# Two-layer MLA/SWA encoder kernel in raw Bass: memory-load semaphores, PSUM bank plan order, and weight-split prefetch points on ACT, DVE and PE

A Trainium2 kernel in raw Bass, reviewed for correctness before it was run.

## The reference

~~~python
import math
import jax, jax.numpy as jnp
from jax import lax
import numpy as np
D_MODEL = 1024
BATCH = 1
SEQ = 512
DEPTH = 2
DEC_BATCH = 1
DEC_SEQ = 512
PAST_LEN = 128
N_MEM = 256
MEM_HEADS = 4
MEM_HEAD_DIM = 128
MEM_WIDTH = MEM_HEADS * MEM_HEAD_DIM
MLA_HEADS = 8
MLA_Q_RANK = 384
MLA_KV_RANK = 256
MLA_NOPE = 128
MLA_ROPE = 64
MLA_V = 128
MLA_QK = MLA_NOPE + MLA_ROPE
ROPE_THETA = 10000.0
SWA_HEADS = 16
SWA_KV_HEADS = 2
SWA_HEAD_DIM = 64
SWA_GROUP = SWA_HEADS // SWA_KV_HEADS
WINDOW = 128
BLOCK = 128
MIX_WIDTH = 1024
BRANCH_WIDTH = MIX_WIDTH + MEM_WIDTH
EPS = 1e-6
NEG = -1e30
N_A = (DEPTH + 1) // 2
N_B = DEPTH // 2
IN_A = MLA_Q_RANK + MLA_KV_RANK + MLA_ROPE + MEM_WIDTH + BRANCH_WIDTH
SPLIT_A = (MLA_Q_RANK, MLA_Q_RANK + MLA_KV_RANK, MLA_Q_RANK + MLA_KV_RANK + MLA_ROPE,
           MLA_Q_RANK + MLA_KV_RANK + MLA_ROPE + MEM_WIDTH)
SWA_Q_W = SWA_HEADS * SWA_HEAD_DIM
SWA_KV_W = SWA_KV_HEADS * SWA_HEAD_DIM
IN_B = SWA_Q_W + 2 * SWA_KV_W + MEM_WIDTH + BRANCH_WIDTH
SPLIT_B = (SWA_Q_W, SWA_Q_W + SWA_KV_W, SWA_Q_W + 2 * SWA_KV_W, SWA_Q_W + 2 * SWA_KV_W + MEM_WIDTH)
kernel_name = 'hybrid_mla_swa_memory_encoder'
def rmsnorm(x, g):
    x32 = x.astype(jnp.float32)
    y = x32 * lax.rsqrt(jnp.mean(x32 * x32, axis=-1, keepdims=True) + EPS)
    return (y * g.astype(jnp.float32)).astype(x.dtype)
def rope_tables(seq):
    inv = 1.0 / (ROPE_THETA ** (jnp.arange(0, MLA_ROPE, 2, dtype=jnp.float32) / MLA_ROPE))
    ang = jnp.arange(seq, dtype=jnp.float32)[:, None] * inv[None, :]
    return jnp.cos(ang), jnp.sin(ang)
def apply_rope(x, cos, sin):
    half = x.shape[-1] // 2
    x1, x2 = x[..., :half], x[..., half:]
    c = cos.astype(x.dtype)
    s = sin.astype(x.dtype)
    return jnp.concatenate([x1 * c - x2 * s, x2 * c + x1 * s], axis=-1)
def alibi_slopes(n):
    return 2.0 ** (-8.0 * jnp.arange(1, n + 1, dtype=jnp.float32) / n)
def mla_mixer(c_q, c_kv, k_r, q_a_norm, w_q_b, kv_a_norm, w_kv_b, q_norm, k_norm):
    B, S, _ = c_q.shape
    q = (rmsnorm(c_q, q_a_norm) @ w_q_b).reshape(B, S, MLA_HEADS, MLA_QK)
    kv = (rmsnorm(c_kv, kv_a_norm) @ w_kv_b).reshape(B, S, MLA_HEADS, MLA_NOPE + MLA_V)
    k_nope, v = kv[..., :MLA_NOPE], kv[..., MLA_NOPE:]
    k = jnp.concatenate([k_nope, jnp.broadcast_to(k_r[:, :, None, :], (B, S, MLA_HEADS, MLA_ROPE))], axis=-1)
    q = rmsnorm(q, q_norm)
    k = rmsnorm(k, k_norm)
    cos, sin = rope_tables(S)
    cos, sin = cos[None, :, None, :], sin[None, :, None, :]
    q = jnp.concatenate([q[..., :MLA_NOPE], apply_rope(q[..., MLA_NOPE:], cos, sin)], axis=-1)
    k = jnp.concatenate([k[..., :MLA_NOPE], apply_rope(k[..., MLA_NOPE:], cos, sin)], axis=-1)
    nq = S // BLOCK
    qb = q.reshape(B, nq, BLOCK, MLA_HEADS, MLA_QK).transpose(1, 0, 2, 3, 4)
    scale = MLA_QK ** -0.5
    def attend(q_blk):
        s = jnp.einsum('bqhd,bkhd->bhqk', q_blk, k).astype(jnp.float32) * scale
        p = jax.nn.softmax(s, axis=-1).astype(v.dtype)
        return jnp.einsum('bhqk,bkhd->bqhd', p, v)
    o = lax.map(attend, qb)
    return o.transpose(1, 0, 2, 3, 4).reshape(B, S, MLA_HEADS * MLA_V)
def swa_mixer(q, k, v, q_norm, k_norm, sink):
    B, S, _ = q.shape
    q = rmsnorm(q.reshape(B, S, SWA_HEADS, SWA_HEAD_DIM), q_norm)
    k = rmsnorm(k.reshape(B, S, SWA_KV_HEADS, SWA_HEAD_DIM), k_norm)
    v = v.reshape(B, S, SWA_KV_HEADS, SWA_HEAD_DIM)
    nq = S // BLOCK
    pad = ((0, 0), (BLOCK, BLOCK), (0, 0), (0, 0))
    kp = jnp.pad(k, pad)
    vp = jnp.pad(v, pad)
    qb = q.reshape(B, nq, BLOCK, SWA_KV_HEADS, SWA_GROUP, SWA_HEAD_DIM).transpose(1, 0, 2, 3, 4, 5)
    slopes = alibi_slopes(SWA_HEADS).reshape(SWA_KV_HEADS, SWA_GROUP)[None, :, :, None, None]
    sink_l = sink.astype(jnp.float32).reshape(SWA_KV_HEADS, SWA_GROUP)[None, :, :, None, None]
    rel = jnp.arange(3 * BLOCK)[None, :] - BLOCK - jnp.arange(BLOCK)[:, None]
    dist = jnp.abs(rel).astype(jnp.float32)
    in_window = jnp.abs(rel) <= WINDOW
    scale = SWA_HEAD_DIM ** -0.5
    def attend(args):
        i, q_blk = args
        start = i * BLOCK
        k_blk = lax.dynamic_slice_in_dim(kp, start, 3 * BLOCK, axis=1)
        v_blk = lax.dynamic_slice_in_dim(vp, start, 3 * BLOCK, axis=1)
        key_pos = start - BLOCK + jnp.arange(3 * BLOCK)
        valid = in_window & ((key_pos >= 0) & (key_pos < S))[None, :]
        s = jnp.einsum('bqkgd,bjkd->bkgqj', q_blk, k_blk).astype(jnp.float32) * scale
        s = jnp.where(valid, s - slopes * dist, NEG)
        sk = jnp.broadcast_to(sink_l, s.shape[:-1] + (1,))
        p = jax.nn.softmax(jnp.concatenate([s, sk], axis=-1), axis=-1)[..., :-1]
        return jnp.einsum('bkgqj,bjkd->bqkgd', p.astype(v_blk.dtype), v_blk)
    o = lax.map(attend, (jnp.arange(nq), qb))
    return o.transpose(1, 0, 2, 3, 4, 5).reshape(B, S, SWA_Q_W)
def memory_attention(q, mem, mem_norm, w_mem_kv, q_norm, k_norm):
    B, S, _ = q.shape
    q = rmsnorm(q.reshape(B, S, MEM_HEADS, MEM_HEAD_DIM), q_norm)
    kv = rmsnorm(mem, mem_norm) @ w_mem_kv
    k = rmsnorm(kv[..., :MEM_WIDTH].reshape(B, N_MEM, MEM_HEADS, MEM_HEAD_DIM), k_norm)
    v = kv[..., MEM_WIDTH:].reshape(B, N_MEM, MEM_HEADS, MEM_HEAD_DIM)
    s = jnp.einsum('bshd,bnhd->bhsn', q, k).astype(jnp.float32) * (MEM_HEAD_DIM ** -0.5)
    p = jax.nn.softmax(s, axis=-1).astype(v.dtype)
    return jnp.einsum('bhsn,bnhd->bshd', p, v).reshape(B, S, MEM_WIDTH)
def trunk(x, mem, p):
    for i in range(DEPTH):
        h = rmsnorm(x, p['norm_in'][i])
        j = i // 2
        if i % 2 == 0:
            z = h @ p['a_w_in'][j]
            c_q, c_kv, k_r, q_mem, gate = jnp.split(z, SPLIT_A, axis=-1)
            mix = mla_mixer(c_q, c_kv, k_r, p['a_q_a_norm'][j], p['a_w_q_b'][j],
                            p['a_kv_a_norm'][j], p['a_w_kv_b'][j], p['a_q_norm'][j], p['a_k_norm'][j])
        else:
            z = h @ p['b_w_in'][j]
            q, k, v, q_mem, gate = jnp.split(z, SPLIT_B, axis=-1)
            mix = swa_mixer(q, k, v, p['b_q_norm'][j], p['b_k_norm'][j], p['b_sink'][j])
        mem_o = memory_attention(q_mem, mem, p['mem_norm'][i], p['w_mem_kv'][i],
                                 p['mem_q_norm'][i], p['mem_k_norm'][i])
        branch = jnp.concatenate([mix, mem_o], axis=-1) * jax.nn.silu(gate)
        x = x + branch @ p['w_out'][i]
    return x
def setup_inputs(seed: int = 0) -> dict:
    key = jax.random.key(seed)
    ks = jax.random.split(key, 24)
    f32 = jnp.float32
    def nrm(k, shape, scale):
        return jax.random.normal(k, shape, f32) * scale
    def gain(k, shape):
        return 1.0 + 0.02 * jax.random.normal(k, shape, f32)
    return {
        'x_prompt': nrm(ks[0], (BATCH, SEQ, D_MODEL), 1.0),
        'x_sample': nrm(ks[1], (DEC_BATCH, DEC_SEQ, D_MODEL), 1.0),
        'mem_prompt': nrm(ks[2], (BATCH, N_MEM, D_MODEL), 1.0),
        'mem_sample': nrm(ks[3], (DEC_BATCH, N_MEM, D_MODEL), 1.0),
        'norm_in': gain(ks[4], (DEPTH, D_MODEL)),
        'w_out': nrm(ks[5], (DEPTH, BRANCH_WIDTH, D_MODEL), BRANCH_WIDTH ** -0.5),
        'mem_norm': gain(ks[6], (DEPTH, D_MODEL)),
        'w_mem_kv': nrm(ks[7], (DEPTH, D_MODEL, 2 * MEM_WIDTH), D_MODEL ** -0.5),
        'mem_q_norm': gain(ks[8], (DEPTH, MEM_HEAD_DIM)),
        'mem_k_norm': gain(ks[9], (DEPTH, MEM_HEAD_DIM)),
        'a_w_in': nrm(ks[10], (N_A, D_MODEL, IN_A), D_MODEL ** -0.5),
        'a_q_a_norm': gain(ks[11], (N_A, MLA_Q_RANK)),
        'a_w_q_b': nrm(ks[12], (N_A, MLA_Q_RANK, MLA_HEADS * MLA_QK), MLA_Q_RANK ** -0.5),
        'a_kv_a_norm': gain(ks[13], (N_A, MLA_KV_RANK)),
        'a_w_kv_b': nrm(ks[14], (N_A, MLA_KV_RANK, MLA_HEADS * (MLA_NOPE + MLA_V)), MLA_KV_RANK ** -0.5),
        'a_q_norm': gain(ks[15], (N_A, MLA_QK)),
        'a_k_norm': gain(ks[16], (N_A, MLA_QK)),
        'b_w_in': nrm(ks[17], (N_B, D_MODEL, IN_B), D_MODEL ** -0.5),
        'b_q_norm': gain(ks[18], (N_B, SWA_HEAD_DIM)),
        'b_k_norm': gain(ks[19], (N_B, SWA_HEAD_DIM)),
        'b_sink': nrm(ks[20], (N_B, SWA_HEADS), 0.5),
    }
def reference(x_prompt, x_sample, mem_prompt, mem_sample, norm_in, w_out, mem_norm, w_mem_kv,
              mem_q_norm, mem_k_norm, a_w_in, a_q_a_norm, a_w_q_b, a_kv_a_norm, a_w_kv_b,
              a_q_norm, a_k_norm, b_w_in, b_q_norm, b_k_norm, b_sink):
    p = {
        'norm_in': norm_in, 'w_out': w_out, 'mem_norm': mem_norm, 'w_mem_kv': w_mem_kv,
        'mem_q_norm': mem_q_norm, 'mem_k_norm': mem_k_norm,
        'a_w_in': a_w_in, 'a_q_a_norm': a_q_a_norm, 'a_w_q_b': a_w_q_b, 'a_kv_a_norm': a_kv_a_norm,
        'a_w_kv_b': a_w_kv_b, 'a_q_norm': a_q_norm, 'a_k_norm': a_k_norm,
        'b_w_in': b_w_in, 'b_q_norm': b_q_norm, 'b_k_norm': b_k_norm, 'b_sink': b_sink,
    }
    y_prompt = trunk(x_prompt, mem_prompt, p)
    y_sample = trunk(x_sample, mem_sample, p)
    return (y_prompt, y_sample)
_drawn_inputs = setup_inputs
def setup_inputs(seed=0):
    import zlib
    import numpy as np
    out = dict(_drawn_inputs(seed))
    spreads = {}
    factors = {'norm_in': 8.0,
     'mem_norm': 8.0,
     'mem_q_norm': 8.0,
     'mem_k_norm': 8.0,
     'a_q_a_norm': 8.0,
     'a_kv_a_norm': 8.0,
     'a_q_norm': 8.0,
     'a_k_norm': 8.0,
     'b_q_norm': 8.0,
     'b_k_norm': 8.0,
     'b_sink': 8.0}
    for name, (base, spread) in spreads.items():
        noise = np.random.default_rng([zlib.crc32(name.encode()), seed]).standard_normal(out[name].shape)
        drawn = base * np.exp(spread * noise) if base else spread * noise
        out[name] = __import__('jax').numpy.asarray(drawn.astype(out[name].dtype))
    for name, factor in factors.items():
        out[name] = (out[name] * factor).astype(out[name].dtype)
    return out
~~~

## The kernel before

This version failed with a semaphore race:

~~~text
SemaphoreRace: Activation (I-722) waits for semaphore $130 mem_loaded >= 16, which can be met by SP (I-172) (incremented it to 16) and also by SP (I-177) (incremented it to 32): on hardware the wait may pass after either.
~~~

Parts that the change does not touch are left out, as marked.

~~~python
import numpy as np
import concourse.bass as bass
from concourse import mybir
from concourse.alu_op_type import AluOpType as ALU
from contextlib import ExitStack
fp32 = mybir.dt.float32
fp32r = mybir.dt.float32r
ACT = mybir.ActivationFunctionType
AX = mybir.AxisListType.X
P = 128
GROUPS = 2
T = 512
NT = T // P
D = 1024
KD = D // P
NMEM = 256
NM = NMEM // P
MH, MD = 4, 128
MW = MH * MD
QR, KVR, RO = 384, 256, 64
HA, NOPE, VD = 8, 128, 128
QK = NOPE + RO
HB, KVB, HD = 16, 2, 64
MIX = 1024
BR = MIX + MW
KB = BR // P
CH = 512
EPS = 1e-6
PAIRS = HA // 2
GAINS = ["in0", "in1", "mem0", "mem1", "mq0", "mq1", "mk0", "mk1", "qa", "kva", "qn", "kn", "bq", "bk"]
GAIN_W = [KD, KD, KD, KD, 1, 1, 1, 1, QR // P, KVR // P, 1, 1, 1, 1]
GAIN_AT = {n: sum(GAIN_W[:i]) for i, n in enumerate(GAINS)}
NGAIN = sum(GAIN_W)
BANKS = 8
NARROW = 256
GATE0 = (QR + KVR + RO + MW, (HB + 2 * KVB) * HD + MW)
FILL = {"mem_q": 2, "mem_first": 2, "mem_s": 2, "mem_pt": 1,
        "a_c": 6, "a_first_q": 2, "a_first_kv": 2, "a_first_t": 4, "a_gates": 2,
        "a_t": 2, "a_s0": 1, "a_q": 0, "a_pt0": 1, "a_s1": 1, "a_kv": 1, "a_pt1": 2, "a_last": 2,
        "b_first": 4, "b_s": 1, "b_pt": 1}
B_BARE = (6, 7)
def plan():
    uses, tiles, chunks, steps = {}, [], {}, []
    order, held, nth = list(range(BANKS)), set(), [0] * BANKS
    def take(names, hold=False):
        for name in names:
            b = next(b for b in order if b not in held)
            order.remove(b)
            order.append(b)
# ... lines 50 to 53 left out
    def tile(tensor, idx, k, c0, width, lo, last, is_last):
        chunks.setdefault(last, []).append(len(tiles))
        tiles.append((tensor, idx, k, c0, width, lo, last if is_last else None))
    def chunk(names, tensor, idx, ks, c0, width, lo="dve"):
        take(names)
        for k in ks:
# ... lines 60 to 62 left out
    def narrow(l, phase):
# ... lines 64 to 70 left out
        for names, tensor, idx, ks, c0 in spec:
            for k in ks:
# ... lines 73 to 78 left out
                yield
    def fill(stream, n):
        for _ in range(n):
            next(stream)
    for l in range(2):
        name = "ab"[l]
        take([("memT", l, j) for j in range(KD // 2)])
        chunk([("memV", l, j) for j in range(NM)], "mem", l, range(KD), MW, MW)
        take([("xT", l, k) for k in range(KD)])
        chunk([("memK", l, j) for j in range(NM)], "mem", l, range(KD), 0, MW)
        chunk(tokens("qmem", l), name, 0, range(KD), GATE0[l] - MW, MW)
        take([("memKT", l, j) for j in range(MH // 2)])
        chunk([("gate", l, 8 + j) for j in range(4)], name, 0, range(KD), GATE0[l] + MIX, CH)
        stream = narrow(l, "gates")
        take([("mqT", l, 0), ("mqT", l, 1)])
        fill(stream, FILL["mem_q"])
        take([("mS", l, 0, j) for j in range(2)])
        fill(stream, FILL["mem_first"])
        for m in range(MH):
            if m + 1 < MH:
                take([("mS", l, m + 1, j) for j in range(2)])
            fill(stream, FILL["mem_s"])
# ... lines 101 to 142 left out
                    take([("aT", p + 1, j) for j in range(6)])
                take([("aO", 2 * p + 1)])
            fill(stream, FILL["a_last"])
            held.clear()
        else:
            chunk(tokens("bKV"), name, 0, range(KD), 2 * CH, 2 * KVB * HD)
            for c in range(2):
                chunk(tokens("bQ", c), name, 0, range(KD), c * CH, CH)
            stream = narrow(l, "late gates")
            take([("bqT", 0), ("bkT", 0)] + tokens("bS", 0))
            fill(stream, FILL["b_first"])
            for h in range(HB):
                if h == B_BARE[-1] + 1:
                    stream = narrow(l, "parts")
                if h + 1 < HB:
                    take([("bkT", 1)] if h + 1 == HB // 2 else [])
                    take(tokens("bS", h + 1))
                if h not in B_BARE:
                    fill(stream, FILL["b_s"])
# ... lines 162 to 173 left out
PARTS = [[(c, range(8, 12)) for c in range(4)] + [(c, range(0, 4)) for c in range(4)],
         [(c, [*range(8, 12), *range(0, 4)]) for c in range(2)]]
OUT_ROWS = [[range(4, 8), range(4, 8)], [range(4, 8), [*range(8, 12), *range(0, 8)]]]
USES, TILES, CHUNKS, STEPS = plan()
NW = len(TILES)
RAW, SPLIT = 4, 3
FIRST = {use: tiles[0] for use, tiles in CHUNKS.items()}
# ... lines 181 to 186 left out
PB = [[1280 * a + sum((window(j)[1] - window(j)[0] + 1) * P for j in range(i)) for i in range(NT)] for a in range(2)]
def trunk_kernel(nc, x, mem, w_a, w_b, w_out, w_mem, w_qb, w_kvb, gains, rope_gq, rope_gk, sink, cos, sin,
# ... lines 189 to 191 left out
    with ctx:
        KIB = 1024
# ... lines 194 to 255 left out
        psum = [ctx.enter_context(nc.psum_tensor(f"bank{b}", [P, CH], fp32)) for b in range(BANKS)]
        const_in = ctx.enter_context(nc.semaphore("const_in"))
        table_self = ctx.enter_context(nc.semaphore("table_self"))
        with nc.Block() as block:
            @block.sync
            def _(sp):
                for dst, src in ((gcol[:], gains), (ident[:], ident_in), (g_in[:, 0, :], rope_gq.partition_broadcast(P)),
                             (g_in[:, 1, :], rope_gk.partition_broadcast(P)), (sinks[:], sink.partition_broadcast(P)),
                             (cs_in[:, 0, :, 0:RO // 2], cos), (cs_in[:, 0, :, RO // 2:], cos),
                             (cs_in[:, 1, :, 0:RO // 2], sin), (cs_in[:, 1, :, RO // 2:], sin)):
                    sp.dma_start(dst, src).then_inc(const_in, 16)
            @block.vector
            def _(dve):
# ... lines 269 to 280 left out
                H = RO // 2
# ... lines 282 to 287 left out
        with nc.Fori(0, GROUPS) as g, ExitStack() as turn, ExitStack() as block_end:
            sems = []
            def sem(name):
                sems.append(turn.enter_context(nc.semaphore(name)))
                return sems[-1]
            bank_full = [sem(f"bank_full{b}") for b in range(BANKS)]
            bank_read = [sem(f"bank_read{b}") for b in range(BANKS)]
            raw_in = [sem(f"raw_in{s}") for s in range(RAW)]
            n_inner = sum(t[6] is None for t in TILES)
            w_hi_done = sem("w_hi_done")
            w_lo_dve = sem("w_lo_dve")
            w_lo_pool = sem("w_lo_pool")
            w_used = sem("w_used")
            x_in = [sem(f"x_in{i}") for i in range(NT)]
            mem_loaded = sem("mem_loaded")
            bias_in = [sem(f"bias_in{s}") for s in range(2)]
            out_done = sem("out_done")
            hi_done = sem("hi_done")
            sq_full = sem("sq_full")
            sq_read = sem("sq_read")
            ss_ready = sem("ss_ready")
            rr_ready = sem("rr_ready")
            xn_used = sem("xn_used")
            ssx_ready = sem("ssx_ready")
# ... lines 312 to 345 left out
                return w_lo_dve if eng == "dve" else w_lo_pool, sum(t[5] == eng for t in TILES[:n + 1])
            block = block_end.enter_context(nc.Block())
            @block.sync
            def _(sp):
                count = Counts()
                def load_mem(l):
                    if l == 1:
                        sp.wait_ge(*full(("out", 0, 0, 0)))
                    for j in range(NM):
                        sp.dma_start(mem_in[:, j, :], mem[g, j * P:(j + 1) * P, :]).then_inc(mem_loaded, 16)
                def load_weights(lo, hi):
                    for n in range(lo, hi):
                        tensor, idx, k, c0, width, _, _ = TILES[n]
                        if n >= RAW:
                            sp.wait_ge(*tile_split(n - RAW))
                        sp.dma_start(w_raw[:, n % RAW, 0:width],
                                         weights[tensor][idx, k * P:(k + 1) * P, c0:c0 + width]).then_inc(raw_in[n % RAW], 16)
                load_mem(0)
                load_weights(0, RAW)
                for i in range(NT):
                    sp.dma_start(xs[:, i, :], x[g, i * P:(i + 1) * P, :]).then_inc(x_in[i], 16)
                for h in range(2):
                    sp.dma_start(bias[:, h, :], alibi[h]).then_inc(bias_in[h], 16)
                load_weights(RAW, FIRST["memV", 1, NM - 1])
                load_mem(1)
                load_weights(FIRST["memV", 1, NM - 1], NW)
            @block.scalar
            def _(act):
                count = Counts()
                def w_hi_to(m):
                    for n in range(count.n.get("w", 0), min(m, NW)):
                        width = TILES[n][4]
                        act.wait_ge(raw_in[n % RAW], 16 * (n // RAW + 1))
                        if n >= SPLIT:
                            act.wait_ge(*tile_free(n - SPLIT))
                        act.activation(w_hi[:, n % SPLIT, 0:width], w_raw[:, n % RAW, 0:width], ACT.Copy).then_inc(w_hi_done, 1)
                        count.n["w"] = n + 1
                def hi(use, out, in_, gain=None, first=True):
                    if first:
                        act.wait_ge(*full(use))
                    act.activation(out, in_, ACT.Copy, scale=1.0 if gain is None else gain).then_inc(hi_done, 1)
                def square(use, in_, n):
                    act.wait_ge(*full(use))
                    k = count("sq")
                    if k > 2:
                        act.wait_ge(sq_read, k - 2)
                    out = sq[:, (k - 1) % 2, 0:n]
                    act.activation(out if len(in_.shape) == 2 else out.rearrange("p (a b) -> p a b", a=in_.shape[1]),
                                       in_, ACT.Square).then_inc(sq_full, 1)
                def row_squares(rows, i):
                    if count("ssx") > 1:
                        act.wait_ge(ssx_ready, count.n["ssx"] - 1)
                    act.activation(sq_rows, rows[:, i, :], ACT.Square, accum_out=ss_x[:, i:i + 1]).then_inc(ssx_ready, 1)
                def exp_tile(use, in_, out, par, c, last=True):
                    ins = act.activation(out, in_, ACT.Exp, bias=nmax[:, par, c:c + 1], accum_out=psumx[:, par, c:c + 1])
                    if last:
                        ins.then_inc(read(use)[0], 1)
                def tanh(l, j):
                    act.wait_ge(*full(("gate", l, j)))
                    act.activation(gate[:, j, :], bank(("gate", l, j))[:], ACT.Tanh, scale=0.5).then_inc(tanh_done, 1)
                def branch_hi(l, j, use):
                    act.wait_ge(*read(use))
                    act.activation(actT[:, j, :], gate[:, j, :], ACT.Copy).then_inc(br_hi, 1)
                def chunk_end():
                    names, _, _, _, is_last = STEPS[count.n["fill"] - 1]
                    if is_last and names[0][0] == "gate" and count.n.get("ended") != names:
                        count.n["ended"] = names
                        for _, l, j in names:
                            tanh(l, j)
                def fill(n):
                    for _ in range(n):
                        if "fill" in count.n:
                            chunk_end()
                        w_hi_to(STEPS[count("fill") - 1][2] + SPLIT)
                for l in range(2):
                    for i in range(NM):
                        act.wait_ge(mem_loaded, 16 * (NM * l + i + 1))
                        row_squares(mem_in, i)
                    w_hi_to(FIRST["memV", l, NM - 1] + SPLIT)
                    for j in range(KD // 2):
                        use = ("memT", l, j)
                        for s in range(2):
                            k = 2 * j + s
                            hi(use, memT[:, 0, k, :], bank(use)[:, s * NMEM:(s + 1) * NMEM],
                               gcol[:, GAIN_AT[f"mem{l}"] + k:GAIN_AT[f"mem{l}"] + k + 1], first=s == 0)
                    w_hi_to(FIRST["memV", l, NM - 1] + SPLIT + 2)
                    for i in range(NT):
                        act.wait_ge(x_in[i], 16) if l == 0 else act.wait_ge(*read(("out", 0, 1, i)))
                        row_squares(xs, i)
                    w_hi_to(FIRST["memK", l, NM - 1] + SPLIT)
# ... lines 436 to 440 left out
                        hi(use, actT[:, k, :], bank(use)[:], gcol[:, GAIN_AT[f"in{l}"] + k:GAIN_AT[f"in{l}"] + k + 1])
                        if k == KD // 2:
                            w_hi_to(FIRST["memK", l, NM - 1] + SPLIT + 1)
                    w_hi_to(FIRST["qmem", l, NT - 1] + SPLIT)
                    for j in range(NM):
                        square(("memK", l, j), bank(("memK", l, j))[:], MW)
                    w_hi_to(FIRST["gate", l, 11] + SPLIT)
                    for i in range(NT):
                        square(("qmem", l, i), bank(("qmem", l, i))[:], MW)
                    w_hi_to(FIRST["gate", l, 11] + SPLIT + 1)
                    for j in range(MH // 2):
                        use = ("memKT", l, j)
                        hi(use, kT[:, 0, j, :], bank(use)[:], gcol[:, GAIN_AT[f"mk{l}"]:GAIN_AT[f"mk{l}"] + 1])
                    w_hi_to(FIRST["gate", l, 1] + SPLIT)
                    for j in range(8, 12):
                        tanh(l, j)
                    gm = gcol[:, GAIN_AT[f"mq{l}"]:GAIN_AT[f"mq{l}"] + 1]
                    def mem_q(m):
                        hi(("mqT", l, m), qT[:, m % 2, 0, :], bank(("mqT", l, m))[:], gm)
                    def mem_exp(m):
                        for j in range(2):
                            use = ("mS", l, m, j)
                            act.wait_ge(max_ready, MAX0[l] + 2 * m + j + 1)
                            for s in range(2):
                                c = 2 * j + s
# ... lines 466 to 483 left out
                    if l == 0:
# ... lines 485 to 490 left out
                        fill(FILL["a_c"])
                        for j in range(5):
                            a = GAIN_AT["qa"] + j
                            hi(("cT", j), cT[:, j, 0, :], bank(("cT", j))[:], gcol[:, a:a + 1])
                        fill(FILL["a_first_q"])
                        def a_q(p):
                            w_hi_to(CHUNKS["aQ", p, NT - 1][-1] + SPLIT)
                            for i in range(NT):
                                square(("aQ", p, i), bank(("aQ", p, i))[:, 0:2 * QK], 2 * QK)
                        def a_kv(p):
                            w_hi_to(CHUNKS["aKV", p, NT - 1][-1] + SPLIT)
                            for i in range(NT):
                                use = ("aKV", p, i)
                                kv = bank(use)[:].rearrange("p (h c) -> p h c", h=2)
                                square(use, kv[:, :, 0:NOPE], 2 * NOPE)
                                hi(use, vbuf[p % 2][:, 0, i, :].rearrange("p (h c) -> p h c", h=2), kv[:, :, NOPE:], first=False)
                        def a_t(p):
                            gq, gk = (gcol[:, GAIN_AT[n]:GAIN_AT[n] + 1] for n in ("qn", "kn"))
                            for j in range(2):
                                hi(("aT", p, j), qT[:, j, 0, :], bank(("aT", p, j))[:], gq)
                            for j in range(2):
                                hi(("aT", p, 2 + j), kT[:, 0, j, :], bank(("aT", p, 2 + j))[:], gk)
                            hi(("aT", p, 4), qT[:, 2, 0, :], bank(("aT", p, 4))[:])
                            for j in range(2):
                                hi(("aT", p, 5), krT[64 * j:64 * j + 64, 0, j, :],
                                   bank(("aT", p, 5))[64 * j:64 * j + 64, :], first=j == 0)
                        def a_exp(h):
                            for i in range(NT):
                                use = ("aS", h, i)
                                act.wait_ge(max_ready, MAX0[0] + 2 * MH + NT * h + i + 1)
                                exp_tile(use, bank(use)[:], probS[:, i, :], h % 2, i)
                        def a_pt(h):
# ... lines 523 to 556 left out
                    else:
# ... lines 558 to 568 left out
                        for i in range(NT):
                            square(("bQ", 1, i), bank(("bQ", 1, i))[:], CH)
                        def b_q(j):
                            hi(("bqT", j), qT[:, j % 2, 0, :], bank(("bqT", j))[:], gcol[:, GAIN_AT["bq"]:GAIN_AT["bq"] + 1])
                        def b_k(c):
# ... lines 574 to 577 left out
                        def b_exp(h):
                            act.wait_ge(max_ready, MAX0[1] + 2 * MH + h + 1)
                            if h + 2 < HB:
                                act.dma_start(bias[:, h % 2, :], alibi[h + 2]).then_inc(bias_in[h % 2], 16)
                            act.activation(esink[:, h % 2, :], nmax[:, h % 2, :], ACT.Exp, bias=sinks[:, h:h + 1]).then_inc(esink_ready, 1)
                            for i in range(NT):
                                lo_b, hi_b = window(i)
                                n = (hi_b - lo_b + 1) * P
                                exp_tile(("bS", h, i), bank(("bS", h, i))[:, 0:n],
                                         prob[:, PB[h % 2][i]:PB[h % 2][i] + n], h % 2, i)
                        b_q(0)
                        b_k(0)
                        b_exp(0)
                        fill(FILL["b_first"])
                        for h in range(HB):
                            if h + 1 < HB:
                                if h + 1 == HB // 2:
                                    b_k(1)
                                b_exp(h + 1)
                            if h not in B_BARE:
# ... lines 598 to 617 left out
                    if l == 1:
                        for c in range(2):
                            for i in range(NT):
                                act.wait_ge(*read(("out", 1, c, i)))
                                act.dma_start(y[g, i * P:(i + 1) * P, c * CH:(c + 1) * CH],
                                                  xs[:, i, c * CH:(c + 1) * CH]).then_inc(out_done, 16)
                act.wait_ge(out_done, 16 * 2 * NT)
            @block.vector
            def _(dve):
                count = Counts()
                def link(ins):
                    ins.then_inc(dve_self, 1)
                    dve.wait_ge(dve_self, count("self"))
                def w_lo_to(m):
                    for n in range(count.n.get("w", 0), min(m, NW)):
                        width = TILES[n][4]
# ... lines 634 to 667 left out
                def row_norm(rows, i):
                    dve.wait_ge(rrx_ready, count("rrx"))
                    dve.tensor_scalar(xn[i], rows[:, i, :], rr_x[:, i:i + 1], None, ALU.mult).then_inc(xn_ready, 1)
                def gate_tile(l, j):
                    use = ("gate", l, j)
                    dve.wait_ge(tanh_done, count("tanh"))
                    dve.scalar_tensor_tensor(out=gate[:, j, :], in0=gate[:, j, :], scalar=1.0, in1=bank(use)[:],
                                                          op0=ALU.add, op1=ALU.mult).then_inc(read(use)[0], 1)
                def gated(use, j, rows=slice(0, P)):
                    dve.wait_ge(*full(use))
                    dve.scalar_tensor_tensor(out=gate[rows, j, :], in0=bank(use)[rows, :], scalar=0.5,
                                                          in1=gate[rows, j, :], op0=ALU.mult, op1=ALU.mult).then_inc(read(use)[0], 1)
                def chunk_end():
                    names, _, _, _, is_last = STEPS[count.n["fill"] - 1]
# ... lines 682 to 715 left out
                for l in range(2):
# ... lines 717 to 740 left out
                            w_lo_to(FIRST["memK", l, NM - 1] + SPLIT + 1)
                    w_lo_to(FIRST["qmem", l, NT - 1] + SPLIT)
                    norm([("memK", l, j) for j in range(NM)], MW, MH,
                         lambda use: bank(use)[:].rearrange("p (h d) -> p h d", h=MH),
                         lambda j: k_mem_st[:, j, :].rearrange("p (h d) -> p h d", h=MH), FIRST["qmem", l, NT - 1] + SPLIT)
                    w_lo_to(FIRST["gate", l, 11] + SPLIT)
                    norm([("qmem", l, i) for i in range(NT)], MW, MH,
                         lambda use: bank(use)[:].rearrange("p (h d) -> p h d", h=MH),
                         lambda i: qs_mem[:, i, :].rearrange("p (h d) -> p h d", h=MH), FIRST["gate", l, 11] + SPLIT)
                    for j in range(MH // 2):
                        use = ("memKT", l, j)
                        lo(use, kT[:, 1, j, :], bank(use)[:], kT[:, 0, j, :], gcol[:, GAIN_AT[f"mk{l}"]:GAIN_AT[f"mk{l}"] + 1])
                    w_lo_to(FIRST["gate", l, 1] + SPLIT)
                    for j in range(8, 12):
                        gate_tile(l, j)
                    gm = gcol[:, GAIN_AT[f"mq{l}"]:GAIN_AT[f"mq{l}"] + 1]
                    def mem_q(m):
                        lo(("mqT", l, m), qT[:, m % 2, 1, :], bank(("mqT", l, m))[:], qT[:, m % 2, 0, :], gm)
                    def mem_max(m):
                        for j in range(2):
                            use = ("mS", l, m, j)
                            dve.wait_ge(*full(use))
                            dve.tensor_reduce(nmax[:, m % 2, 2 * j:2 * j + 2], bank(use)[:].rearrange("p (a b) -> p a b", a=2),
                                                  AX, ALU.max, negate=True).then_inc(max_ready, 1)
# ... lines 765 to 786 left out
                    if l == 0:
# ... lines 788 to 800 left out
                        w_lo_to(FIRST["gate", l, 5] + SPLIT)
                        norm([("cq", i) for i in range(NT)], QR, 1, lambda use: bank(use)[:, 0:QR].unsqueeze(1),
                             lambda i: c_st[:, i, 0:QR].unsqueeze(1), FIRST["gate", l, 5] + SPLIT)
                        fill(FILL["a_c"])
                        for j in range(5):
                            a = GAIN_AT["qa"] + j
                            lo(("cT", j), cT[:, j, 1, :], bank(("cT", j))[:], cT[:, j, 0, :], gcol[:, a:a + 1])
                        fill(FILL["a_first_q"])
                        def a_q(p):
                            for i in range(NT):
                                sums(2 * QK, 2, ss[:, 2 * i:2 * i + 2])
                            wait_rr()
                            dve.wait_ge(rope_read, p)
                            for i in range(NT):
                                use = ("aQ", p, i)
                                q = bank(use)[:, 0:2 * QK].rearrange("p (h d) -> p h d", h=2)
                                scale_heads(use, rope_in[:, i, :, :], q[:, :, NOPE:], rr[:, 2 * i:2 * i + 2], last=False)
                                scale_heads(use, q_st[:, i, 0:2 * NOPE].rearrange("p (h d) -> p h d", h=2), q[:, :, 0:NOPE],
                                            rr[:, 2 * i:2 * i + 2])
                        def a_kv(p):
                            for i in range(NT):
                                use = ("aKV", p, i)
                                sums(2 * NOPE, 2, ss[:, 2 * i:2 * i + 2])
                                kv = bank(use)[:].rearrange("p (h c) -> p h c", h=2)
                                v = vbuf[p % 2]
                                lo(use, v[:, 1, i, :].rearrange("p (h c) -> p h c", h=2), kv[:, :, NOPE:],
                                   v[:, 0, i, :].rearrange("p (h c) -> p h c", h=2), last=False)
                            dve.wait_ge(sq_read, count.n["sq"])
                            sv = ss[:, 0:2 * NT].rearrange("p (t h) -> p t h", h=2)
                            dve.tensor_tensor(sv, sv, ss_kr[:].unsqueeze(2).to_broadcast([P, NT, 2]), ALU.add).then_inc(ss_ready, 1)
                            wait_rr()
                            for i in range(NT):
                                use = ("aKV", p, i)
                                kv = bank(use)[:].rearrange("p (h c) -> p h c", h=2)
                                scale_heads(use, k_st[:, i, 0:2 * NOPE].rearrange("p (h d) -> p h d", h=2), kv[:, :, 0:NOPE],
                                            rr[:, 2 * i:2 * i + 2])
                        def a_t(p):
                            gq, gk = (gcol[:, GAIN_AT[n]:GAIN_AT[n] + 1] for n in ("qn", "kn"))
                            for j in range(2):
                                lo(("aT", p, j), qT[:, j, 1, :], bank(("aT", p, j))[:], qT[:, j, 0, :], gq)
# ... lines 841 to 888 left out
                    else:
# ... lines 890 to 904 left out
                        for c in range(2):
                            after = (FIRST["bQ", 1, NT - 1] if c == 0 else FIRST["gate", l, 5]) + SPLIT
                            w_lo_to(after)
                            norm([("bQ", c, i) for i in range(NT)], CH, CH // HD,
                                 lambda use: bank(use)[:].rearrange("p (h d) -> p h d", d=HD),
                                 lambda i: qs_b[:, i, c * CH:(c + 1) * CH].rearrange("p (h d) -> p h d", d=HD), after)
                        def b_q(j):
                            lo(("bqT", j), qT[:, j % 2, 1, :], bank(("bqT", j))[:], qT[:, j % 2, 0, :],
                               gcol[:, GAIN_AT["bq"]:GAIN_AT["bq"] + 1])
# ... lines 914 to 924 left out
                                n = (hi_b - lo_b + 1) * P
                                c0 = (lo_b - i + 1) * P
                                ins = dve.tensor_tensor_reduce(out=bank(use)[:, 0:n], in0=bank(use)[:, 0:n],
                                                               in1=bias[:, h % 2, c0:c0 + n], scale=1.0, scalar=-3.0e38,
                                                               op0=ALU.add, op1=ALU.max, accum_out=mx[:, h % 2, i:i + 1])
                            link(ins)
                            dve.tensor_scalar(nmax[:, h % 2, :], mx[:, h % 2, :], sinks[:, h:h + 1], -1.0, ALU.max, ALU.mult).then_inc(max_ready, 1)
                        def b_p(h):
                            over_sum([("bS", h, i) for i in range(NT)], h % 2, sink=True).then_inc(rinv_ready, 1)
                        b_q(0)
                        b_k(0)
                        b_max(0)
                        b_p(0)
                        fill(FILL["b_first"])
                        for h in range(HB):
                            if h + 1 < HB:
                                if h + 1 == HB // 2:
                                    b_k(1)
                                b_max(h + 1)
# ... lines 944 to 970 left out
            def _(pool):
# ... lines 972 to 993 left out
                def branch_lo(l, j):
                    pool.wait_ge(br_hi, count("br"))
                    nc.gpsimd.tensor_tensor(brlo[:, j, :], gate[:, j, :], actT[:, j, :].bitcast(fp32), ALU.subtract).then_inc(br_lo, 1)
                def rotate(out, src, a, shape):
                    H = RO // 2
# ... lines 999 to 1012 left out
                for l in range(2):
# ... lines 1014 to 1030 left out
                    if l == 0:
                        shape = [P, NT, 2, RO]
                        def a_q(p):
                            batch(2 * NT, QK, NT)
                            pool.wait_ge(*read(("aQ", p, NT - 1)))
                            dst = q_st[:, :, 2 * NOPE:].rearrange("p t (h r) -> p t h r", h=2)
                            ins, tmp = rotate(dst, rope_in[:], 0, shape)
# ... lines 1038 to 1080 left out
            def _(pe):
# ... lines 1082 to 1106 left out
                def tok_chunk(uses, width):
                    project(uses, KD, lambda k, j, w: (hT(k, j), w), lambda use: bank(use)[:, 0:width])
                def gate_chunk(l, j0):
                    project([("gate", l, j0 + j) for j in range(4)], KD, lambda k, j, w: (cols(w, j), hT(k)),
                            lambda use: bank(use)[:])
# ... lines 1112 to 1137 left out
                for l in range(2):
# ... lines 1139 to 1158 left out
                            if i == 0:
                                pe.wait_ge(*vacant(use))
                            ins = nc.tensor.transpose(bank(use)[:, i * P:(i + 1) * P], xn[i][:, k * P:(k + 1) * P], ident[:])
                            if i == NT - 1:
                                ins.then_inc(full(use)[0], 1)
                    mem_chunk("memK")
                    for k in range(KD):
                        pe.wait_ge(*read(("xT", l, k)))
                    tok_chunk([("qmem", l, i) for i in range(NT)], MW)
                    for j in range(NM):
                        pe.wait_ge(*read(("memK", l, j)))
                    for j in range(MH // 2):
                        use = ("memKT", l, j)
                        pe.wait_ge(*vacant(use))
                        transposes(use, [k_mem_st[:, t, (2 * j + s) * MD:(2 * j + s + 1) * MD] for s in range(2) for t in range(NM)])
                    gate_chunk(l, 8)
                    def mem_q(m):
                        pe.wait_ge(*vacant(("mqT", l, m)))
                        for i in range(NT):
                            pe.wait_ge(*read(("qmem", l, i)))
                        transposes(("mqT", l, m), [qs_mem[:, i, m * MD:(m + 1) * MD] for i in range(NT)])
                    def mem_s(m):
                        pe.wait_ge(*read(("mqT", l, m)))
                        pe.wait_ge(*read(("memKT", l, m // 2)))
                        for j in range(2):
# ... lines 1184 to 1221 left out
                    if l == 0:
# ... lines 1223 to 1239 left out
                        def a_t(p):
                            for i in range(NT):
                                pe.wait_ge(*read(("aQ", p, i)))
                                pe.wait_ge(*read(("aKV", p, i)))
                            pe.wait_ge(q_rope, p + 1)
                            pe.wait_ge(k_rope, p + 1)
# ... lines 1246 to 1303 left out
                    else:
                        tok_chunk([("bKV", i) for i in range(NT)], 2 * KVB * HD)
                        for c in range(2):
                            tok_chunk([("bQ", c, i) for i in range(NT)], CH)
                        def b_q(j):
                            for i in range(NT):
                                pe.wait_ge(*read(("bQ", j // 4, i)))
                            pe.wait_ge(*vacant(("bqT", j)))
                            transposes(("bqT", j), [qs_b[:, i, j * P:(j + 1) * P] for i in range(NT)])
                        def b_k(c):
# ... lines 1314 to 1316 left out
                            transposes(("bkT", c), [ks_b[:, i, c, :, :].rearrange("p a d -> p (a d)") for i in range(NT)])
                        def b_s(h):
                            pe.wait_ge(*read(("bqT", h // 2)))
                            pe.wait_ge(*read(("bkT", h // (HB // KVB))))
                            for i in range(NT):
# ... lines 1322 to 1324 left out
                                mm3(bank(use)[:, 0:(hi_b - lo_b + 1) * P],
                                             tuple(qT[:, (h // 2) % 2, a, i * P:(i + 1) * P] for a in range(2)),
                                             tuple(krT[:, a, h % 2, lo_b * P:(hi_b + 1) * P] for a in range(2)), True, True).then_inc(full(use)[0], 1)
                        def b_pt(h):
                            for k in range(NT):
                                use = ("bPT", h, k)
# ... lines 1331 to 1340 left out
                            pe.wait_ge(*vacant(use))
                            c = h // (HB // KVB)
                            for k in range(NT):
                                lo_q, hi_q = window(k)
                                pe.wait_ge(*read(("bPT", h, k)))
                                ins = mm3(bank(use)[:, lo_q * P:(hi_q + 1) * P],
                                          tuple(v0[:, a, k, c * P:(c + 1) * P] for a in range(2)),
                                          tuple(probT[:, a, k, 0:(hi_q - lo_q + 1) * P] for a in range(2)), k == 0, k == NT - 1, skip=True)
                            ins.then_inc(full(use)[0], 1)
                        b_q(0)
                        b_k(0)
                        b_s(0)
                        fill(FILL["b_first"])
                        for h in range(HB):
                            if h + 1 < HB:
                                if h + 1 == HB // 2:
                                    b_k(1)
                                b_s(h + 1)
                            if h not in B_BARE:
# ... lines 1360 to 1378 left out
def kernel(**inputs):
# ... lines 1380 to 1407 left out
    args = {k: nc.dram_tensor(f"in_{k}", v.shape, mybir.dt.from_np(v.dtype), kind="ExternalInput").ap() for k, v in arrays.items()}
    y = nc.dram_tensor("out_y", (GROUPS, T, D), fp32, kind="ExternalOutput").ap()
# ... lines 1410 to 1414 left out
~~~

## The change

The version gives each of the two memory tiles its own load semaphore, so that a wait on one tile cannot be met by the other tile's DMA. It moves the wide gate projection (gates 8 to 11) ahead of the memory-key transposes, so that the TensorE has matmul work while the memory keys and queries are being normalised. It moves four late-gate weight steps ahead of the first SWA query transpose. It also lets ACT split one more weight tile around the MLA query and key/value projections, and gives DVE weight-split calls of its own there.

~~~diff
--- before.py
+++ after.py
@@ -36,9 +36,9 @@
 GATE0 = (QR + KVR + RO + MW, (HB + 2 * KVB) * HD + MW)
 FILL = {"mem_q": 2, "mem_first": 2, "mem_s": 2, "mem_pt": 1,
         "a_c": 6, "a_first_q": 2, "a_first_kv": 2, "a_first_t": 4, "a_gates": 2,
         "a_t": 2, "a_s0": 1, "a_q": 0, "a_pt0": 1, "a_s1": 1, "a_kv": 1, "a_pt1": 2, "a_last": 2,
-        "b_first": 4, "b_s": 1, "b_pt": 1}
+        "b_q": 4, "b_first": 0, "b_s": 1, "b_pt": 1}
 B_BARE = (6, 7)
 def plan():
     uses, tiles, chunks, steps = {}, [], {}, []
     order, held, nth = list(range(BANKS)), set(), [0] * BANKS
@@ -86,10 +86,10 @@
         chunk([("memV", l, j) for j in range(NM)], "mem", l, range(KD), MW, MW)
         take([("xT", l, k) for k in range(KD)])
         chunk([("memK", l, j) for j in range(NM)], "mem", l, range(KD), 0, MW)
         chunk(tokens("qmem", l), name, 0, range(KD), GATE0[l] - MW, MW)
+        chunk([("gate", l, 8 + j) for j in range(4)], name, 0, range(KD), GATE0[l] + MIX, CH)
         take([("memKT", l, j) for j in range(MH // 2)])
-        chunk([("gate", l, 8 + j) for j in range(4)], name, 0, range(KD), GATE0[l] + MIX, CH)
         stream = narrow(l, "gates")
         take([("mqT", l, 0), ("mqT", l, 1)])
         fill(stream, FILL["mem_q"])
         take([("mS", l, 0, j) for j in range(2)])
@@ -148,8 +148,9 @@
             chunk(tokens("bKV"), name, 0, range(KD), 2 * CH, 2 * KVB * HD)
             for c in range(2):
                 chunk(tokens("bQ", c), name, 0, range(KD), c * CH, CH)
             stream = narrow(l, "late gates")
+            fill(stream, FILL["b_q"])
             take([("bqT", 0), ("bkT", 0)] + tokens("bS", 0))
             fill(stream, FILL["b_first"])
             for h in range(HB):
                 if h == B_BARE[-1] + 1:
@@ -298,9 +299,9 @@
             w_lo_dve = sem("w_lo_dve")
             w_lo_pool = sem("w_lo_pool")
             w_used = sem("w_used")
             x_in = [sem(f"x_in{i}") for i in range(NT)]
-            mem_loaded = sem("mem_loaded")
+            mem_loaded = [sem(f"mem_loaded{j}") for j in range(NM)]
             bias_in = [sem(f"bias_in{s}") for s in range(2)]
             out_done = sem("out_done")
             hi_done = sem("hi_done")
             sq_full = sem("sq_full")
@@ -351,9 +352,9 @@
                 def load_mem(l):
                     if l == 1:
                         sp.wait_ge(*full(("out", 0, 0, 0)))
                     for j in range(NM):
-                        sp.dma_start(mem_in[:, j, :], mem[g, j * P:(j + 1) * P, :]).then_inc(mem_loaded, 16)
+                        sp.dma_start(mem_in[:, j, :], mem[g, j * P:(j + 1) * P, :]).then_inc(mem_loaded[j], 16)
                 def load_weights(lo, hi):
                     for n in range(lo, hi):
                         tensor, idx, k, c0, width, _, _ = TILES[n]
                         if n >= RAW:
@@ -418,9 +419,9 @@
                             chunk_end()
                         w_hi_to(STEPS[count("fill") - 1][2] + SPLIT)
                 for l in range(2):
                     for i in range(NM):
-                        act.wait_ge(mem_loaded, 16 * (NM * l + i + 1))
+                        act.wait_ge(mem_loaded[i], 16 * (l + 1))
                         row_squares(mem_in, i)
                     w_hi_to(FIRST["memV", l, NM - 1] + SPLIT)
                     for j in range(KD // 2):
                         use = ("memT", l, j)
@@ -446,15 +447,14 @@
                         square(("memK", l, j), bank(("memK", l, j))[:], MW)
                     w_hi_to(FIRST["gate", l, 11] + SPLIT)
                     for i in range(NT):
                         square(("qmem", l, i), bank(("qmem", l, i))[:], MW)
-                    w_hi_to(FIRST["gate", l, 11] + SPLIT + 1)
+                    w_hi_to(FIRST["gate", l, 1] + SPLIT)
+                    for j in range(8, 12):
+                        tanh(l, j)
                     for j in range(MH // 2):
                         use = ("memKT", l, j)
                         hi(use, kT[:, 0, j, :], bank(use)[:], gcol[:, GAIN_AT[f"mk{l}"]:GAIN_AT[f"mk{l}"] + 1])
-                    w_hi_to(FIRST["gate", l, 1] + SPLIT)
-                    for j in range(8, 12):
-                        tanh(l, j)
                     gm = gcol[:, GAIN_AT[f"mq{l}"]:GAIN_AT[f"mq{l}"] + 1]
                     def mem_q(m):
                         hi(("mqT", l, m), qT[:, m % 2, 0, :], bank(("mqT", l, m))[:], gm)
                     def mem_exp(m):
@@ -496,15 +496,17 @@
                         def a_q(p):
                             w_hi_to(CHUNKS["aQ", p, NT - 1][-1] + SPLIT)
                             for i in range(NT):
                                 square(("aQ", p, i), bank(("aQ", p, i))[:, 0:2 * QK], 2 * QK)
+                            w_hi_to(CHUNKS["aQ", p, NT - 1][-1] + SPLIT + 1)
                         def a_kv(p):
                             w_hi_to(CHUNKS["aKV", p, NT - 1][-1] + SPLIT)
                             for i in range(NT):
                                 use = ("aKV", p, i)
                                 kv = bank(use)[:].rearrange("p (h c) -> p h c", h=2)
                                 square(use, kv[:, :, 0:NOPE], 2 * NOPE)
                                 hi(use, vbuf[p % 2][:, 0, i, :].rearrange("p (h c) -> p h c", h=2), kv[:, :, NOPE:], first=False)
+                            w_hi_to(CHUNKS["aKV", p, NT - 1][-1] + SPLIT + 1)
                         def a_t(p):
                             gq, gk = (gcol[:, GAIN_AT[n]:GAIN_AT[n] + 1] for n in ("qn", "kn"))
                             for j in range(2):
                                 hi(("aT", p, j), qT[:, j, 0, :], bank(("aT", p, j))[:], gq)
@@ -584,8 +586,9 @@
                                 lo_b, hi_b = window(i)
                                 n = (hi_b - lo_b + 1) * P
                                 exp_tile(("bS", h, i), bank(("bS", h, i))[:, 0:n],
                                          prob[:, PB[h % 2][i]:PB[h % 2][i] + n], h % 2, i)
+                        fill(FILL["b_q"])
                         b_q(0)
                         b_k(0)
                         b_exp(0)
                         fill(FILL["b_first"])
@@ -746,14 +749,14 @@
                     w_lo_to(FIRST["gate", l, 11] + SPLIT)
                     norm([("qmem", l, i) for i in range(NT)], MW, MH,
                          lambda use: bank(use)[:].rearrange("p (h d) -> p h d", h=MH),
                          lambda i: qs_mem[:, i, :].rearrange("p (h d) -> p h d", h=MH), FIRST["gate", l, 11] + SPLIT)
+                    w_lo_to(FIRST["gate", l, 1] + SPLIT)
+                    for j in range(8, 12):
+                        gate_tile(l, j)
                     for j in range(MH // 2):
                         use = ("memKT", l, j)
                         lo(use, kT[:, 1, j, :], bank(use)[:], kT[:, 0, j, :], gcol[:, GAIN_AT[f"mk{l}"]:GAIN_AT[f"mk{l}"] + 1])
-                    w_lo_to(FIRST["gate", l, 1] + SPLIT)
-                    for j in range(8, 12):
-                        gate_tile(l, j)
                     gm = gcol[:, GAIN_AT[f"mq{l}"]:GAIN_AT[f"mq{l}"] + 1]
                     def mem_q(m):
                         lo(("mqT", l, m), qT[:, m % 2, 1, :], bank(("mqT", l, m))[:], qT[:, m % 2, 0, :], gm)
                     def mem_max(m):
@@ -806,10 +809,12 @@
                             a = GAIN_AT["qa"] + j
                             lo(("cT", j), cT[:, j, 1, :], bank(("cT", j))[:], cT[:, j, 0, :], gcol[:, a:a + 1])
                         fill(FILL["a_first_q"])
                         def a_q(p):
+                            w_lo_to(CHUNKS["aQ", p, NT - 1][-1] + SPLIT)
                             for i in range(NT):
                                 sums(2 * QK, 2, ss[:, 2 * i:2 * i + 2])
+                            w_lo_to(CHUNKS["aQ", p, NT - 1][-1] + SPLIT + 1)
                             wait_rr()
                             dve.wait_ge(rope_read, p)
                             for i in range(NT):
                                 use = ("aQ", p, i)
@@ -817,8 +822,9 @@
                                 scale_heads(use, rope_in[:, i, :, :], q[:, :, NOPE:], rr[:, 2 * i:2 * i + 2], last=False)
                                 scale_heads(use, q_st[:, i, 0:2 * NOPE].rearrange("p (h d) -> p h d", h=2), q[:, :, 0:NOPE],
                                             rr[:, 2 * i:2 * i + 2])
                         def a_kv(p):
+                            w_lo_to(CHUNKS["aKV", p, NT - 1][-1] + SPLIT)
                             for i in range(NT):
                                 use = ("aKV", p, i)
                                 sums(2 * NOPE, 2, ss[:, 2 * i:2 * i + 2])
                                 kv = bank(use)[:].rearrange("p (h c) -> p h c", h=2)
@@ -827,8 +833,9 @@
                                    v[:, 0, i, :].rearrange("p (h c) -> p h c", h=2), last=False)
                             dve.wait_ge(sq_read, count.n["sq"])
                             sv = ss[:, 0:2 * NT].rearrange("p (t h) -> p t h", h=2)
                             dve.tensor_tensor(sv, sv, ss_kr[:].unsqueeze(2).to_broadcast([P, NT, 2]), ALU.add).then_inc(ss_ready, 1)
+                            w_lo_to(CHUNKS["aKV", p, NT - 1][-1] + SPLIT + 1)
                             wait_rr()
                             for i in range(NT):
                                 use = ("aKV", p, i)
                                 kv = bank(use)[:].rearrange("p (h c) -> p h c", h=2)
@@ -930,8 +937,9 @@
                             link(ins)
                             dve.tensor_scalar(nmax[:, h % 2, :], mx[:, h % 2, :], sinks[:, h:h + 1], -1.0, ALU.max, ALU.mult).then_inc(max_ready, 1)
                         def b_p(h):
                             over_sum([("bS", h, i) for i in range(NT)], h % 2, sink=True).then_inc(rinv_ready, 1)
+                        fill(FILL["b_q"])
                         b_q(0)
                         b_k(0)
                         b_max(0)
                         b_p(0)
@@ -1164,15 +1172,15 @@
                     mem_chunk("memK")
                     for k in range(KD):
                         pe.wait_ge(*read(("xT", l, k)))
                     tok_chunk([("qmem", l, i) for i in range(NT)], MW)
+                    gate_chunk(l, 8)
                     for j in range(NM):
                         pe.wait_ge(*read(("memK", l, j)))
                     for j in range(MH // 2):
                         use = ("memKT", l, j)
                         pe.wait_ge(*vacant(use))
                         transposes(use, [k_mem_st[:, t, (2 * j + s) * MD:(2 * j + s + 1) * MD] for s in range(2) for t in range(NM)])
-                    gate_chunk(l, 8)
                     def mem_q(m):
                         pe.wait_ge(*vacant(("mqT", l, m)))
                         for i in range(NT):
                             pe.wait_ge(*read(("qmem", l, i)))
@@ -1346,8 +1354,9 @@
                                 ins = mm3(bank(use)[:, lo_q * P:(hi_q + 1) * P],
                                           tuple(v0[:, a, k, c * P:(c + 1) * P] for a in range(2)),
                                           tuple(probT[:, a, k, 0:(hi_q - lo_q + 1) * P] for a in range(2)), k == 0, k == NT - 1, skip=True)
                             ins.then_inc(full(use)[0], 1)
+                        fill(FILL["b_q"])
                         b_q(0)
                         b_k(0)
                         b_s(0)
                         fill(FILL["b_first"])
~~~

## The check

The check is the build for the chip, then a run in the instruction-level simulator with its race detector on. The run must end, and the outputs must be finite and agree with the reference within bounds. The ways it can end:

A. it passes
B. a data race: two accesses to the same memory (SBUF, PSUM or DRAM) that nothing orders, a PSUM bank conflict among them
C. a semaphore race: a wait that different increments can meet, or an increment or clear that is not ordered with a wait and can change what the wait sees
D. deadlock or hang: instructions wait on each other for ever, whether the build finds the cycle, the simulator stops, or the run times out
E. NaN or inf turns up in an output or on the way
F. wrong values: finite, but they differ from the reference by more than the check allows
G. a read of memory that was never written or still holds another tile's data, or an access out of bounds
H. the build refuses the kernel: no space, an operand or instruction that the hardware rules do not allow, or a check of the builder such as low-precision accumulation
I. the chip stops the program with an error

## The review, before the run

**Memory loads.** `mem_loaded[j]` now receives one 16 per layer, and ACT waits `16 * (l + 1)` on `mem_loaded[i]`. The layer-1 DMA is issued only after `sp.wait_ge(*full(("out", 0, 0, 0)))`. That matmul follows, through the norms, the transposes and the branch, ACT's layer-0 wait. So 16 can only come from the first DMA and 32 only from the second. This ordering also covers the reuse of `mem_in`. The new semaphores go through `sem()`, so they join `sems` like the others.

**Other DMA semaphores.** `x_in` has one DMA per semaphore. `raw_in` slots are reloaded only after `tile_split(n - RAW)`. `bias_in[h % 2]` is refilled after the `max_ready` of the head that read it. `out_done` is waited at its full total, 16·8 = 128. All are sound.

**Bank plan for the gate move.** `take` creates no tiles, so the `TILES` order is unchanged and only the banks move.
- In layer 0, memK takes 6,7, qmem 0–3, gates 8–11 take 4–7, memKT 0,1 and mqT 2,3.
- The LRU order after mqT is 4,5,6,7,0,1,2,3, the same as before, so later allocation is unchanged.
- Gates 10 and 11 need memK read, which DVE does in its first `norm`. memKT needs qmem 0 and 1 read, which DVE does in the second `norm`, before `gate_tile`.

**Order across engines.** PE, ACT and DVE all now run qmem, gates 8–11, memKT.
- ACT finishes the qmem squares before `w_hi_to(FIRST["gate", l, 1] + SPLIT)`. That call needs PE to have used all eight gate tiles.
- PE needs DVE's low parts, the last three of which come after the qmem norm. The norm needs the squares, Pool's `rr` and the high parts of the fourth and fifth gate tiles, which ACT makes once PE has used the first two, whose low parts DVE makes before the norm, so there is no cycle.
- `tanh_done` and `hi_done` are counted separately, and the order within each is unchanged.

**Extra prefetch in `a_q` and `a_kv`.** With `last` the final chunk tile, `SPLIT + 1` reaches tile last+3.
- ACT then needs `tile_free(last)`. Its squares have already waited for every token tile to be full, so PE has consumed `last`.
- Raw tile last+3 needs `tile_split(last - 1)`, also done by then.
- DVE's first added `w_lo_to` needs high parts that ACT makes before its squares. DVE's `sums` already depended on those squares.
- DVE's second call comes after all `sums`, so ACT's `sq_read` waits are met.
- SP's `load_mem(1)` barrier sits at the layer-1 memV tiles, well past these.

**Late gates in layer 1.** `b_q` 4 plus `b_first` 0 keeps the step total.
- Gates 4,5 now take the banks of bQ0 tokens 0,1. bqT and bkT take those of tokens 2,3, and `bS` 0 takes the four bQ1 banks. All are read by DVE's two `norm` calls before its `fill`.
- The gate banks are held and six are left, as before. After six further takes the LRU order has the same form as before.
- The four steps are half of an eight-tile chunk, so no new chunk end falls among them. The `ended` guard covers the previous chunk.

**Least trusted place.** Pool is not edited. If Pool makes low parts for late-gate tiles and first waits on head 0 (for instance through `rinv_ready`), then PE's early `fill(FILL["b_q"])` would wait on Pool while Pool waits on `b_s(0)`. The same would follow if Pool had its own `b_first` fill, now zero. The hidden lines leave this open. `chunk` defaults to `lo="dve"`, and the new calls on DVE suggest that DVE splits the tiles after these chunks.

**Data and numerics.** Reuse of `gate`, `kT`, `w_hi`, `w_lo` and `sq` is still ordered by PE's use counts, the bank semaphores and `sq_read`. No operand, shape or formula changes. The fp32r high/low products and the max-subtracted softmax are as they were.

Chances: A 0.73, B 0.03, C 0.06, D 0.10, E 0.01, F 0.03, G 0.01, H 0.02, I 0.01.

Forecast: A

## The result

The version passed the check.

## Why

**The memory loads.** The run of the earlier version decides this place. Both loads of a layer raised one `mem_loaded`, and the tool reported that ACT's wait for 16 "can be met by SP (I-172) (incremented it to 16) and also by SP (I-177) (incremented it to 32)".

Now `mem_loaded[j]` gets one 16 per layer, and ACT waits with `act.wait_ge(mem_loaded[i], 16 * (l + 1))`. The second 16 cannot come early, because SP issues the layer-1 load after `sp.wait_ge(*full(("out", 0, 0, 0)))`. That output needs `actT` written by ACT's `branch_hi`, which stands after both layer-0 waits in ACT's program.

A small slip would have been to keep `16 * (NM * l + i + 1)` with the new list. ACT's layer-0 wait on tile 1 would then ask for 32 from a semaphore holding 16. SP's next increment stands behind the layer-0 output, which is itself behind ACT, so neither could move (not run).

**Gates 8 to 11 before memKT.** PE, ACT and DVE were all reordered alike. In layer 0 the gates take banks 4–7 and memKT takes 0 and 1. Banks 6 and 7 are freed by DVE's memK `norm`, and banks 0 and 1 by its qmem `norm`. Both stand before `gate_tile`. The bank order after mqT is the old one, so this part of the change moves no later use.

Had ACT kept its `hi` of memKT in the old place, its last call would have been `w_hi_to(FIRST["gate", l, 11] + SPLIT + 1)`. That gives high parts for the first four of eight gate tiles. PE, still in `gate_chunk(l, 8)`, would need the fifth. ACT, at `act.wait_ge(*full(use))` for memKT, would wait for transposes that PE issues after that chunk, a deadlock (not run).

**Prefetch by one more tile.** With `last` the final chunk tile, `SPLIT + 1` reaches tile last+3. ACT needs `tile_free(last)`, and its squares have already waited for every token bank of that chunk. SP's raw slot needs `tile_split(last - 1)`. DVE's second `w_lo_to` stands after all the `sums`.

Above them it could have hung. ACT's later squares wait with `act.wait_ge(sq_read, k - 2)`, and ACT makes tile last+3 only after the fourth square. This assumes that DVE splits that tile and waits for its high part, and those lines are left out (not run).

**Late gates before the first query transpose.** `b_q` 4 plus `b_first` 0 keeps the total of steps. The new `fill(FILL["b_q"])` stands before `b_q(0)` on PE, ACT and DVE, and in the same place in `plan()`. Leaving it out on one engine would shift its `STEPS` count by four against the others.

**What the evidence does not settle.** One pass covers all parts together; no run has one part alone. The earlier run is known only by its race report, so nothing shown speaks of the old order beyond that point. Whether Pool splits any weight tile is left open by the lines left out. The pass shows that Pool's program fits the new order, not by which line. No run shows whether the reordering saves time.

## On a chip

The pass does not show timing, so whether TensorE idles less is open; no chip run or profile is shown. The Trainium skill's page "ScalarE: Activation LUTs" gives measured trn2 table errors, up to 165 ULP for `exp`, and nothing shown says whether the simulator reproduces them, so the margin against the bounds on a chip is open too.

## The review in hindsight

The forecast was right. The deciding step for the known fault was the argument on `mem_loaded[j]`. It found one DMA per layer on each semaphore, and the second one held behind `sp.wait_ge(*full(("out", 0, 0, 0)))`, so each waited value has a single source. The second deciding step was to compare the order qmem, gates 8–11, memKT on all three edited engines. It also noted that ACT's call to `FIRST["gate", l, 1] + SPLIT` needs all eight gate tiles used.

The review named the unedited Pool block as the least trusted place and left it open, giving deadlock 0.10. That was a fair reading, since the Pool lines which would answer it are left out. The run closed it.

One small gap is real. The bank numbers of the gate move were worked out for layer 0 only. Layer 1 follows, as far as the printed lines of `plan()` show, because `held.clear()` stands at the end of the layer-0 branch and, with no bank held, the plan then takes the same sequence of banks under other labels. The review could have said so in a line.

## What to carry to other kernels

When several DMAs in flight raise one semaphore and a wait asks for less than their total, give each buffer its own, rework every waited value with it, and check that a buffer's next DMA is ordered after the wait on its last. The race report above and the Trainium skill's page "DMA: Bandwidth & Descriptors" both show that a shared count does not tell which transfer has landed. When a block of work moves in a kernel with hand-placed waits, compare its place in the program of every engine that takes part and in the plan that assigns banks. For a deeper prefetch, name the last consumer that must free the slot and check that each engine's new wait stands after the work which lets that consumer finish.
